# A change to a kernel

A Trainium2 kernel in Tile. Each change is traced through the code before it is run; then its result is given, and at the end why.

## The inputs

From the reference program:

~~~python
D_MODEL = 1024
BATCH = 1
SEQ = 1024
DEPTH = 1
EPS = 1e-6
Q_BLOCK = 128
H_A = 8
QK_NOPE = 128
QK_ROPE = 64
V_DIM = 128
Q_LORA = 256
KV_LORA = 128
ROPE_THETA = 10000.0
H_B = 16
KV_B = 4
GROUP = H_B // KV_B
HD_B = 64
WINDOW = 128
NUM_BUCKETS = 32
MAX_DISTANCE = 128
D_FF = 2816
CONV_W = 3
W_IN_SIZES = (Q_LORA, KV_LORA + QK_ROPE, H_B * HD_B, KV_B * HD_B, KV_B * HD_B, D_MODEL, D_MODEL)
W_IN_COLS = sum(W_IN_SIZES)
W_IN_SPLITS = tuple(int(s) for s in np.cumsum(W_IN_SIZES)[:-1])
kernel_name = "hybrid_mla_swa_gated_convffn_encoder"
_drawn_inputs = setup_inputs
def setup_inputs(seed: int = 0) -> dict:
    key = jax.random.key(seed)
    ks = jax.random.split(key, 20)
    f32 = jnp.float32
    L = DEPTH
    def nrm(k, shape, scale):
        return jax.random.normal(k, shape, f32) * scale
    def gain(k, shape):
        return 1.0 + 0.05 * jax.random.normal(k, shape, f32)
    return {
        "x": jax.random.normal(ks[0], (BATCH, SEQ, D_MODEL), f32),
        "positions": jnp.arange(SEQ, dtype=jnp.int32),
        "norm1_g": gain(ks[1], (L, D_MODEL)),
        "w_in": nrm(ks[2], (L, D_MODEL, W_IN_COLS), D_MODEL ** -0.5),
        "q_a_norm_g": gain(ks[3], (L, Q_LORA)),
        "w_q_b": nrm(ks[4], (L, Q_LORA, H_A * (QK_NOPE + QK_ROPE)), Q_LORA ** -0.5),
        "kv_a_norm_g": gain(ks[5], (L, KV_LORA)),
        "w_kv_b": nrm(ks[6], (L, KV_LORA, H_A * (QK_NOPE + V_DIM)), KV_LORA ** -0.5),
        "rel_bias": nrm(ks[7], (NUM_BUCKETS, H_B), 0.5),
        "sinks": nrm(ks[8], (L, H_B), 0.5),
        "w_out": nrm(ks[9], (L, D_MODEL, D_MODEL), D_MODEL ** -0.5),
        "norm2_g": gain(ks[10], (L, D_MODEL)),
        "w_up": nrm(ks[11], (L, D_MODEL, 2 * D_FF), D_MODEL ** -0.5),
        "conv_w": nrm(ks[12], (L, CONV_W, 2 * D_FF), CONV_W ** -0.5),
        "conv_b": nrm(ks[13], (L, 2 * D_FF), 0.02),
        "w_down": nrm(ks[14], (L, D_FF, D_MODEL), D_FF ** -0.5),
        "final_norm_g": gain(ks[15], (D_MODEL,)),
    }
def setup_inputs(seed=0):
    import zlib
    import numpy as np
    out = dict(_drawn_inputs(seed))
    spreads = {}
    factors = {'norm1_g': 6.766,
     'q_a_norm_g': 8.0,
     'kv_a_norm_g': 8.0,
     'sinks': 8.0,
     'conv_b': 22.712,
     'norm2_g': 8.0}
    for name, (base, spread) in spreads.items():
        noise = np.random.default_rng([zlib.crc32(name.encode()), seed]).standard_normal(out[name].shape)
        drawn = base * np.exp(spread * noise) if base else spread * noise
        out[name] = __import__('jax').numpy.asarray(drawn.astype(out[name].dtype))
    for name, factor in factors.items():
        out[name] = (out[name] * factor).astype(out[name].dtype)
    return out
~~~

## The kernel

This version passes the check below. Parts that the changes do not touch are left out, as marked.

~~~python
import math
from contextlib import ExitStack
import numpy as np
import concourse.bass as bass
import concourse.tile as tile
from concourse import mybir
from concourse._compat import with_exitstack
from concourse.masks import make_identity
F32 = mybir.dt.float32
BF16 = mybir.dt.bfloat16
F32R = mybir.dt.float32r
I32 = mybir.dt.int32
# ... lines 13 to 16 left out
P = 128
S = 1024
D = 1024
NT = S // P
KD = D // P
# ... lines 22 to 29 left out
KV_B = 4
HD_B = 64
# ... lines 32 to 35 left out
HQ = P // 2
BAND = HQ + 2 * WINDOW
LAT = Q_LORA + KV_LORA + ROPE
C_Q = LAT
C_K = C_Q + H_B * HD_B
C_V = C_K + KV_B * HD_B
C_GA = C_V + KV_B * HD_B
# ... lines 43 to 54 left out
SECOND = 'PE'.split()
FIRST = "PE Activation".split()
ORDER = 'b0 a0 d0 b1 a1 d1'.split()
# ... lines 58 to 64 left out
def f32(ap):
    return ap.bitcast(F32)
@with_exitstack
def encoder_layer(ctx, tc, x, positions, norm1_g, w_in, q_a_norm_g, w_q_b, kv_a_norm_g, w_kv_b,
# ... lines 69 to 74 left out
    wp = ctx.enter_context(tc.tile_pool(name="wp", bufs=1))
# ... lines 76 to 88 left out
    def weights(src, a, b, pool=None):
        raw = wp.tile([P, a, b], F32, tag="raw", bufs=2, name="raw")
        nc.sync.dma_start(raw, src)
        n = 4 if pool is None else 1
        hi = (pool or wp).tile([P, a, b], F32R, tag="whi", bufs=n, name="whi")
        lo = (pool or wp).tile([P, a, b], F32R, tag="wlo", bufs=n, name="wlo")
        nc.scalar.copy(hi, raw)
        for i in range(0, a, a // 2):
            q = slice(i, i + a // 2)
            nc.gpsimd.tensor_tensor(lo[:, q], raw[:, q], f32(hi[:, q]), op=ALU.subtract)
        return hi, lo
    def weights4(src, a, b, c):
        raw = wp.tile([P, a, b, c], F32, tag="raw", bufs=2, name="raw")
        for i in range(a):
            nc.sync.dma_start(raw[:, i], src[:, i])
        hi = wp.tile([P, a, b, c], F32R, tag="whi", bufs=4, name="whi")
        lo = wp.tile([P, a, b, c], F32R, tag="wlo", bufs=4, name="wlo")
        nc.scalar.copy(hi, raw)
        for i in range(a):
            nc.gpsimd.tensor_tensor(lo[:, i], raw[:, i], f32(hi[:, i]), op=ALU.subtract)
        return hi, lo
# ... lines 110 to 112 left out
    def split(hi, lo, src):
        nc.scalar.copy(hi, src)
        nc.vector.tensor_tensor(lo, src, f32(hi), op=ALU.subtract)
    def three(ps, terms):
        n = len(terms)
        for i, (a, b) in enumerate(terms):
            nc.tensor.matmul(ps, a, b, start=(i == 0), stop=(i == n - 1))
# ... lines 120 to 155 left out
    for j in range(2):
        ht_h.append(big([P, KD, 512], f"ht_h{j}"))
        ht_l.append(big([P, KD, 512], f"ht_l{j}"))
    with ExitStack() as p0:
        rp = p0.enter_context(tc.tile_pool(name="rp", bufs=1))
        ps = p0.enter_context(tc.tile_pool(name="ps0", bufs=1, space=PSUM))
# ... lines 162 to 164 left out
        def load_x(i):
            xts.append(rp.tile([P, D], F32, tag="xt", bufs=4, name="xt"))
            nc.sync.dma_start(xts[i], x[i * P:(i + 1) * P, :])
        def load_wl(j):
            raw = rp.tile([P, 2, LAT], F32, tag="wraw", bufs=4, padded_shape=[P, 2, 512], name="wlraw")
            nc.sync.dma_start(raw, w_in[2 * P * j:2 * P * (j + 1), :LAT].rearrange("(k p) c -> p k c", p=P))
            hi = rp.tile([P, 2, LAT], F32R, name=f"wlhi{j}")
            lo = rp.tile([P, 2, LAT], F32R, name=f"wllo{j}")
            wl.append((hi, lo, raw))
        def wl_hi(j, eng):
            hi, _, raw = wl[j]
            if eng is nc.scalar:
                eng.copy(hi, raw)
            else:
                eng.tensor_copy(hi, raw)
        def wl_lo(j, eng):
            hi, lo, raw = wl[j]
            eng.tensor_tensor(lo, raw, f32(hi), op=ALU.subtract)
        warm = ps.tile([P, 512], F32, tag="pj", bufs=4, name="warm")
        for _ in range(WARM):
# ... lines 185 to 204 left out
        def normed(i):
            xt = xts[i]
            for c in range(2 if i == 0 else 1):
                c = slice(c * 512, (c + 1) * 512) if i == 0 else slice(0, D)
                nc.vector.scalar_tensor_tensor(xt[:, c], xt[:, c], rs[i], n1row[:, c], op0=ALU.mult, op1=ALU.mult)
            pt = pts[i] = ps.tile([P, KD, P], F32, tag="pt", bufs=2, name="pt")
            for k in range(KD):
                nc.tensor.transpose(pt[:, k, :], xt[:, k * P:(k + 1) * P], ident)
        def parted(i):
            hf, tok = i // 4, slice(i % 4 * P, (i % 4 + 1) * P)
            split(ht_h[hf][:, :, tok], ht_l[hf][:, :, tok], pts.pop(i))
        pjs = {}
        def latents(i, ks=range(KD)):
            if i not in pjs:
                pjs[i] = ps.tile([P, 512], F32, tag="pj", bufs=4, name="pj")
            tok = slice(i % 4 * P, (i % 4 + 1) * P)
            for k in ks:
                wh, wlo = wl[k // 2][0][:, k % 2, :], wl[k // 2][1][:, k % 2, :]
                th, tl = ht_h[i // 4][:, k, tok], ht_l[i // 4][:, k, tok]
                for j, (a, b) in enumerate(((th, wh), (th, wlo), (tl, wh))):
# ... lines 225 to 252 left out
        for t in range(KD):
            if t < KD:
                tb_d[t] = dp.tile([2, HQ, TW], F32, name=f"tb_d{t}")
                nc.sync.dma_start(tb_d[t], tc_d[2 * t:2 * t + 2, None, :].broadcast_to([2, HQ, TW]))
        srow = row(rp, sinks, H_B, "srow")
        for j in range(2):
            rows = slice(j * HQ, (j + 1) * HQ)
# ... lines 260 to 266 left out
        def absorb_load():
            for src in (wq_v[:, 0, :, :NOPE], wq_v[:, 1, :, :NOPE], kv_w[:, :, :NOPE]):
                raw = rp.tile([P, H_A, NOPE], F32, tag="wraw", bufs=4, name="wqn")
                nc.sync.dma_start(raw, src)
                wqn.append(raw)
        def absorb_turn(h):
# ... lines 273 to 276 left out
            nc.scalar.copy(wt, pw[:, :3])
        def absorb(h):
            wt = wts.pop(h)
# ... lines 280 to 285 left out
        def rope_tables():
            pos_i = rp.tile([P, NT], I32, tag="wt", bufs=2, padded_shape=[P, 3 * P], name="pos_i")
# ... lines 288 to 298 left out
            nc.vector.tensor_scalar(kk, kk, MAGIC, None, op0=ALU.subtract)
            kh_ = rp.tile(shape, F32, name="kh_")
            nc.vector.tensor_scalar(kh_, kk, 1.0 / 4096.0, MAGIC, op0=ALU.mult, op1=ALU.add)
            nc.vector.tensor_scalar(kh_, kh_, MAGIC, 4096.0, op0=ALU.subtract, op1=ALU.mult)
            nc.vector.tensor_tensor(kk, kk, kh_, op=ALU.subtract)
# ... lines 304 to 311 left out
        def tile_step(i):
# ... lines 313 to 329 left out
            pj = pjs.pop(i)
# ... lines 331 to 342 left out
            if i >= NT - 2:
                j = slice(0, 4) if i == NT - 2 else slice(4, NT)
                kt1, kt2 = [rp.tile([P, 4, ROPE], F32, tag="jq", bufs=2, name="kt") for _ in range(2)]
# ... lines 346 to 365 left out
    def absorb_into(u, pair, pj):
        qs[u] = pair
        h, hf = u % H_A, u // H_A
        tok = slice(hf * 512, (hf + 1) * 512)
        terms = []
        for k in range(2):
            wh, wlo = [w[:, k, h % 4] for w in wqk[u // 4]]
            terms += [(wh, lt["h"][:, k, tok]), (wh, lt["l"][:, k, tok]), (wlo, lt["h"][:, k, tok])]
        three(pj, terms)
        split(pair[0], pair[1], pj)
    with ExitStack() as pa:
        ap_ = pa.enter_context(tc.tile_pool(name="ap_", bufs=1, reuse_waits="tile"))
        ps = pa.enter_context(tc.tile_pool(name="psA", bufs=1, space=PSUM, reuse_waits="tile"))
        def project(w, hf, post):
            hi, lo = w()
            pj = ps.tile([P, 512], F32, tag="pj", bufs=3, name="pj")
            tok = slice(hf * 512, (hf + 1) * 512)
            for k in range(KD):
                for j, (a, b) in enumerate(((hi, ht_h[hf]), (hi, ht_l[hf]), (lo, ht_h[hf]))):
# ... lines 385 to 389 left out
        def once(c0):
            got = []
            def w():
                if not got:
                    got.append(columns(w_in, c0, P))
# ... lines 395 to 397 left out
        def keys(g):
            w = once(C_K + g * HD_B)
            def post(pj, tok):
                if tok.start == 0:
                    for gg in (g, g + 1):
                        kws[gg] = [ap_.tile([P, S], F32R, tag="kw", bufs=4, name="kw") for _ in range(2)]
                for j in range(2):
                    kh, kl = kws[g + j]
                    a = slice(j * HD_B, (j + 1) * HD_B)
                    b = slice((1 - j) * HD_B, (2 - j) * HD_B)
                    nc.scalar.copy(kh[a, tok], pj[a, :])
                    nc.scalar.copy(kh[b, tok], pj[a, :])
                    nc.vector.tensor_tensor(kl[a, tok], pj[a, :], f32(kh[a, tok]), op=ALU.subtract)
                    nc.vector.tensor_tensor(kl[b, tok], pj[a, :], f32(kh[a, tok]), op=ALU.subtract)
            return [project(w, hf, post) for hf in range(2)]
        qss = {}
        def queries(t):
            w = once(C_Q + t * P)
            def post(pj, tok):
                hf = tok.start // 512
                qss[t, hf] = ap_.tile([P, 512 // HQ, 2, HQ], F32R, tag="qs", bufs=4, name="qs")
                for j in range(2):
                    q_ = qss[t, hf][:, :, j]
                    a = slice(j * HD_B, (j + 1) * HD_B)
                    b = slice((1 - j) * HD_B, (2 - j) * HD_B)
                    src = pj[a, :].rearrange("p (m c) -> p m c", c=HQ)
                    nc.scalar.mul(q_[a], src, HD_B ** -0.5)
                    nc.vector.scalar_tensor_tensor(q_[b], src, HD_B ** -0.5, f32(q_[a]),
                                                   op0=ALU.mult, op1=ALU.subtract)
            return [project(w, hf, post) for hf in range(2)]
        gts = {}
        def gates(t, name, c0):
            w = once(c0 + t * P)
            def post(pj, tok):
                hf = tok.start // 512
                g_ = ap_.tile([P, 512], F32, tag="g", bufs=6, name="g")
                gts[t, name, hf] = g_
                nc.vector.tensor_copy(g_, pj)
                if (name, hf) == ("a", 1):
                    for nm_, h_ in (("b", 0), ("b", 1), ("a", 0), ("a", 1)):
                        nc.scalar.activation(gts[t, nm_, h_], gts[t, nm_, h_], AF.Sigmoid)
                    for h_ in range(2):
                        nc.sync.dma_start(ga_d[t][:, h_ * 512:(h_ + 1) * 512], gts.pop((t, "a", h_)))
            return [project(w, hf, post) for hf in range(2)]
        ltiles = []
        def load_lt(n):
            while len(ltiles) < min(n, NT):
                lt_ = ap_.tile([P, c_kr], F32, tag="ob", bufs=3, padded_shape=[P, 512], name="ltile")
                nc.sync.dma_start(lt_, lat_d[len(ltiles)])
                ltiles.append(lt_)
        load_lt(1)
        vw = ap_.tile([P, NT, KV_B, 2 * HD_B], F32R, name="vw")
        def values():
            wv = [columns(w_in[4 * P * j:4 * P * (j + 1)], C_V, KV_B * HD_B) for j in range(2)]
            for i in range(NT):
                tok = slice(i % 4 * P, (i % 4 + 1) * P)
                pj = ps.tile([P, 512], F32, tag="pj", bufs=3, name="pv")
                pv = pj[:, :KV_B * HD_B]
                terms = []
                for k in range(KD):
                    wh, wlo = wv[k // 4][0][:, k % 4, :], wv[k // 4][1][:, k % 4, :]
                    th, tl = ht_h[i // 4][:, k, tok], ht_l[i // 4][:, k, tok]
                    terms += [(th, wh), (th, wlo), (tl, wh)]
                three(pv, terms)
                split(vw[:, i, :, :HD_B], vw[:, i, :, HD_B:], pv.rearrange("p (g d) -> p g d", d=HD_B))
                yield
        def rotated():
            wr = weights4(wq_v[:, :, :, NOPE:], 2, H_A, ROPE)
            def turn(*srcs):
                pt = ps.tile([P, 512], F32, tag="sc", bufs=2, name="ptq")
                for c, src in enumerate(srcs):
                    nc.tensor.transpose(pt[:, c * P:(c + 1) * P], src, ident)
                return pt.rearrange("p (c t) -> p c t", t=P)
            def turned_q(i, t1):
                pf = turn(*[t1[:, 2 * c:2 * c + 2] for c in range(4)])
                qt_ = ap_.tile([P, H_A, P], F32R, tag="qs", bufs=4, name="qt_")
                for j in range(2):
                    a = slice(j * ROPE, (j + 1) * ROPE)
                    b = slice((1 - j) * ROPE, (2 - j) * ROPE)
                    nc.scalar.copy(qt_[a, j::2], pf[a])
                    nc.vector.tensor_tensor(qt_[b, j::2], pf[a], f32(qt_[a, j::2]), op=ALU.subtract)
                nc.sync.dma_start(qr_d[i // 4][:, :, i % 4 * P:(i % 4 + 1) * P], f32(qt_))
            last = None
            parts = {}
            krr = ap_.tile([P, NT, 2, ROPE], F32, tag="qs", bufs=4, name="krr")
            for j in range(0, NT, 4):
                j = slice(j, j + 4)
                nc.gpsimd.tensor_copy(krr[:, j], kr[:, j, None, :].broadcast_to([P, 4, 2, ROPE]))
            def prep(i):
# ... lines 487 to 494 stand in the diff
                parts[i] = lh, ll
            prep(0)
            for i in range(NT):
                yield
                lh, ll = parts.pop(i)
                pj = ps.tile([P, 512], F32, tag="pj", bufs=3, name="pjr")
                pr = pj.rearrange("p (h c) -> p h c", c=ROPE)
                terms = []
                for k in range(2):
                    terms += [(lh[:, k], wr[0][:, k]), (lh[:, k], wr[1][:, k]), (ll[:, k], wr[0][:, k])]
                three(pr, terms)
                if i + 1 < NT:
                    prep(i + 1)
                if last is not None:
                    turned_q(i - 1, last)
                sh = [P, H_A, ROPE]
                t1 = ap_.tile(sh, F32, tag="g", bufs=6, name="t1")
                t2 = ap_.tile(sh, F32, tag="g", bufs=6, name="t2")
                hsh = [P, H_A, hr]
                rope(t1, pr, cosv[:, i, None, :].broadcast_to(hsh), sinv[:, i, None, :].broadcast_to(hsh), t1, t2)
                last = t1
            yield
            turned_q(NT - 1, last)
            yield
        def dense_start(j):
            if j == 1:
                for j in range(2):
                    lt[j] = big([P, H_A, 512], f"qr{j}")
                    for c in range(0, H_A, 2):
                        nc.sync.dma_start(f32(lt[j][:, c:c + 2]), qr_d[j][:, c:c + 2])
                return
            for nm_, d_ in (("h", lt_d[0]), ("l", lt_d[1])):
                lt[nm_] = big([P, 4, S], "lt_" + nm_)
                for c in range(4):
                    nc.sync.dma_start(f32(lt[nm_][:, c]), d_[:, c])
            return
            yield
        def absorb_early(u):
            raw = wp.tile([P, 2, 512], F32R, tag="raw", bufs=2, name="qearly")
            absorb_into(u, [raw[:, j] for j in range(2)], ps.tile([P, 512], F32, tag="pj", bufs=3, name="pje"))
            return
            yield
# ... lines 537 to 543 stand in the diff
                bt = bts[t] = ap_.tile([P, BAND], F32, tag="bt", bufs=2, name="bt")
                for j in range(2):
                    nc.sync.dma_start(bt[j * HQ:(j + 1) * HQ],
                                      bass.AP(tb_d[t].tensor, tb_d[t].offset + j * HQ * TW + P - 1,
                                              [[TW - 1, HQ], [1, BAND]]))
            bt = bts[t]
            flat = sts[t, n] = ap_.tile([P, 2 * BAND + 2], F32, tag="st", bufs=3, name="st")
            nm = cp.tile([P, 2], F32, tag="nm", bufs=4, name="nm")
            sm = cp.tile([P, 2], F32, tag="sm", bufs=4, name="sm")
            spans = []
            for e in range(2):
                q0 = (2 * n + e) * HQ
                k0, k1 = max(q0 - WINDOW, 0), min(q0 + HQ + WINDOW, S)
                a = 1 + e * BAND + k0 - q0 + WINDOW
                spans.append((k0, k1, a, a + k1 - k0, k0 - q0 + WINDOW))
            if n == 0:
                nc.gpsimd.memset(flat[:, 1 + BAND:1 + BAND + HQ], 0.0)
            if n == NT - 1:
                nc.gpsimd.memset(flat[:, 1 + BAND - HQ:1 + BAND], 0.0)
            ends = [spans[0][2] - 1, spans[1][3]]
            nc.gpsimd.tensor_copy(flat[:, ends[0]:ends[1] + 1:ends[1] - ends[0]],
                                  nsink[:, t:t + 1].broadcast_to([P, 2]))
            for e in range(2):
                k0, k1, a, b, c0 = spans[e]
                m = 2 * n + e
                sc = ps.tile([P, 512], F32, tag="sc", bufs=2, name="sc")
                q_ = qss[t, m // 8][:, m % 8].rearrange("p j q -> p (j q)")
                three(sc[:, :k1 - k0], [(q_, kws[g][0][:, k0:k1]), (q_, kws[g][1][:, k0:k1])])
                nc.vector.tensor_tensor_reduce(
                    out=flat[:, a:b], in0=sc[:, :k1 - k0], in1=bt[:, c0:c0 + k1 - k0], scale=-1.0,
                    scalar=nsink[:, t:t + 1], op0=ALU.add, op1=ALU.min, accum_out=nm[:, e:e + 1])
                ex = flat[:, a - 1:b] if e == 0 else flat[:, a:b + 1]
                nc.scalar.activation(ex, ex, AF.Exp, bias=nm[:, e:e + 1], scale=-1.0, accum_out=sm[:, e:e + 1])
            ri = cp.tile([P, 2], F32, tag="ri", bufs=4, name="ri")
            nc.vector.reciprocal(ri, sm)
            if 0 < n < NT - 1:
                pn = flat[:, 1:1 + 2 * BAND].rearrange("p (e c) -> p e c", e=2)
                nc.gpsimd.tensor_tensor(pn, pn, ri[:, :, None].broadcast_to([P, 2, BAND]), op=ALU.mult)
            else:
                for e in range(2):
# ... lines 584 to 595 stand in the diff
            lo, hi = int(n == 0), 4 - int(n == NT - 1)
# ... lines 597 to 614 stand in the diff
                obs[t, hf] = ap_.tile([P, 512], F32, tag="ob", bufs=3, name="ob")
# ... lines 616 to 631 stand in the diff
            for j in range(2):
                nc.vector.tensor_tensor(ob[j * HD_B:(j + 1) * HD_B, q0].rearrange("p (e q) -> p e q", q=HQ),
                                        pov[:HD_B, :, j], t2[:, :, j], op=ALU.add)
            if n == NT - 1:
                for hf in range(2):
                    ob = obs.pop((t, hf))
                    nc.vector.tensor_tensor(ob, ob, gts.pop((t, "b", hf)), op=ALU.mult)
                    nc.sync.dma_start(mb_d[t][:, hf * 512:(hf + 1) * 512], ob)
        def drain(gen):
            for _ in gen:
                pass
        rot = rotated()
        next(rot)
        for _ in values():
            next(rot, None)
        drain(rot)
        for gen in keys(0):
            drain(gen)
        q0_ = queries(0)
        drain(q0_[0])
        s1(0, 0)
        drain(q0_[1])
        def steps():
            for t in range(KD):
                gb, ga = gates(t, "b", C_GB), gates(t, "a", C_GA)
                if t < KD - 1:
                    q_ = queries(t + 1)
                    gens = [gb[0], gb[1], ga[0], q_[0], ga[1], q_[1]]
                    total = 24
                    if t % 4 == 3:
                        gens += keys((t + 1) // 2)
                        total = 32
                else:
                    gens = [dict(b=gb, a=ga, d=[dense_start(0), dense_start(1)])[c][int(i)] for c, i in ORDER] + [absorb_early(u) for u in range(PRE)]
                    total = END
                chain_ = (None for gen in gens for _ in gen)
                done, pos = 0, 0
                for n in range(NT):
                    for stage in range(3):
                        if stage == 0:
                            if n + 1 < NT:
                                s1(t, n + 1)
                            elif t + 1 < KD:
                                s1(t + 1, 0)
                        elif stage == 1:
                            s2(t, n)
                        elif n > 0:
                            s3(t, n - 1)
# ... lines 680 to 689 stand in the diff
                    if n == NT - 1:
                        drain(chain_)
# ... lines 692 to 699 stand in the diff
                pass
        drain(todo)
        s3(KD - 1, NT - 1)
    ck.close()
    c1 = ExitStack()
    cc1 = c1.enter_context(tc.tile_pool(name="cc1", bufs=1, reuse_waits="tile"))
    def sub(eng, dst, a, b):
        eng.tensor_tensor(dst, a, b, op=ALU.subtract)
    def add(eng, dst, a, b):
        eng.tensor_tensor(dst, a, b, op=ALU.add)
    x2_d = [[dp.tile([P, 512], F32, name=f"x2_d{i}_{cf}") for cf in range(2)] for i in range(NT)]
    tiles = [(0, i) for i in range(NT)] + [(1, i) for i in (6, 7, 2, 3, 0, 4, 1, 5)]
    wos = {0: [], 1: []}
    mparts = {}
    def load_mixed(n):
        cf, i = tiles[n]
        if cf == 1 and n < NT + 2:
            return
        t = [cc1.tile([P, KD, P], F32R, tag="mh", bufs=5, name="mh") for _ in range(2)]
        mparts[i] = [[t[j][:, k] for k in range(KD)] for j in range(2)]
        for j in range(2):
            if i < 4:
                nc.sync.dma_start(f32(t[j]), mx_d[0][:, i, j])
                continue
            nc.sync.dma_start(f32(t[j][:, :KD - 1]), mx_d[1][:, i - 4, j, :KD - 1])
            if cf == 0:
                mparts[i][j][KD - 1] = late_mixed[j][:, (i - 4) * P:(i - 3) * P]
            else:
                nc.sync.dma_start(f32(t[j][:, KD - 1]), mx_l[:, i - 4, j])
    wo_raw = []
    late_mixed = []
    def out_product(n, py, xt):
        cf, i = tiles[n]
        cols = slice(cf * 512, (cf + 1) * 512)
        m = mparts[i]
        terms = []
        for j, (wh, wlo) in wos[cf]:
            for k in range(2):
                mh, ml = m[0][2 * j + k], m[1][2 * j + k]
                terms += [(mh, wh[:, k]), (mh, wlo[:, k]), (ml, wh[:, k])]
        three(py, terms)
        add(nc.vector, xt, py, xt)
        nc.sync.dma_start(x2_d[i][cf], xt)
    with ExitStack() as pb:
        bp = pb.enter_context(tc.tile_pool(name="bp", bufs=1, reuse_waits="tile"))
        ps = pb.enter_context(tc.tile_pool(name="psB", bufs=1, space=PSUM, reuse_waits="tile"))
        lt_h, lt_l = lt["h"], lt["l"]
        scale = 1.0 / math.sqrt(NOPE + ROPE)
        def absorbed(u):
            pair = [bp.tile([P, 512], F32R, tag="q", bufs=4, name="q") for _ in range(2)]
            absorb_into(u, pair, ps.tile([P, 512], F32, tag="pj", bufs=1, name="pjq"))
        pes = {}
        def scores(i):
            u, qt = i // 4, i % 4
            h, qr = u % H_A, lt[u // H_A]
            qh, ql = qs[u]
            q0 = slice(qt * P, (qt + 1) * P)
            sc = ps.tile([P, S], F32, tag="sc", bufs=2, name="sc")
            for kf in range(2):
                kc = slice(kf * 512, (kf + 1) * 512)
                three(sc[:, kc], [(qh[:, q0], lt_h[:, 2, kc]), (qh[:, q0], lt_l[:, 2, kc]), (ql[:, q0], lt_h[:, 2, kc]),
                                  (qr[:, h, q0], lt_h[:, 3, kc]), (qr[:, h, q0], lt_l[:, 3, kc])])
            nm = cp.tile([P, 1], F32, tag="nmb", bufs=4, name="nmb")
            nc.vector.tensor_reduce(nm, sc, axis=AX.X, op=ALU.max, negate=True)
            nms = cp.tile([P, 1], F32, tag="nms", bufs=4, name="nms")
            nc.vector.tensor_scalar(nms, nm, scale, None, op0=ALU.mult)
            sm = cp.tile([P, 1], F32, tag="smb", bufs=4, name="smb")
            pe = pes[i] = bp.tile([P, S], F32, tag="p", bufs=3, name="p")
            nc.scalar.activation(pe, sc, AF.Exp, bias=nms, scale=scale, accum_out=sm)
            ri = cp.tile([P, 1], F32, tag="rib", bufs=4, name="rib")
            nc.vector.reciprocal(ri, sm)
            nc.gpsimd.tensor_tensor(pe, pe, ri.broadcast_to([P, S]), op=ALU.mult)
        pT = {}
        def turned(i):
            u, qt = i // 4, i % 4
            pe = pes.pop(i)
            if qt == 0:
                pT[u] = [[bp.tile([P, 4, 512], F32R, tag="pT", bufs=4, name="pT") for _ in range(2)] for _ in range(2)]
            qq = slice(qt * P, (qt + 1) * P)
            for gk in range(2):
                pt = ps.tile([P, 4, P], F32, tag="pt", bufs=2, name="pt")
                for c in range(4):
                    kcol = (gk * 4 + c) * P
                    nc.tensor.transpose(pt[:, c, :], pe[:, kcol:kcol + P], ident)
                split(pT[u][0][gk][:, :, qq], pT[u][1][gk][:, :, qq], pt)
        ocs = {}
        def weighted(u):
            th, tl = pT.pop(u)
            po = ps.tile([P, 512], F32, tag="po", bufs=1, name="po")
            terms = []
            for gk in range(2):
                for c in range(4):
                    vh, vl = ct[0][:, gk * 4 + c, :], ct[1][:, gk * 4 + c, :]
                    terms += [(vh, th[gk][:, c, :]), (vh, tl[gk][:, c, :]), (vl, th[gk][:, c, :])]
            three(po, terms)
            oh_, ol_ = [bp.tile([P, 512], F32R, tag="oc", bufs=2, name="oc") for _ in range(2)]
            split(oh_, ol_, po)
            ocs[u] = oh_, ol_
        def mixed(u):
            h, hf = u % H_A, u // H_A
            tok = slice(hf * 512, (hf + 1) * 512)
            oh_, ol_ = ocs.pop(u)
            pj = ps.tile([P, 512], F32, tag="pj", bufs=1, name="pjo")
            wh, wlo = wv[0][:, h, :], wv[1][:, h, :]
            three(pj, [(wh, oh_), (wh, ol_), (wlo, oh_)])
# ... lines 805 to 809 left out
            if u == ni // 4 - 1:
                late_mixed.extend([cc1.tile([P, 512], F32R, tag="tt", bufs=2, name="late") for _ in range(2)])
                add(nc.vector, mbt, mbt, gat)
                nc.scalar.copy(late_mixed[0], mbt)
# ... lines 814 to 818 left out
            nc.scalar.copy(gat.bitcast(F32R), mbt)
            sub(nc.gpsimd, mbt.bitcast(F32R), mbt, gat)
            for j, src in enumerate((gat, mbt)):
# ... lines 822 to 829 left out
        split(ct[0], ct[1], cv)
        wvr = wp.tile([P, H_A, VD], F32, tag="raw", bufs=2, name="wvr")
        nc.sync.dma_start(wvr, kv_w[:, :, NOPE:])
        wv = [bp.tile([P, H_A, VD], F32R, name=f"wv{j}") for j in range(2)]
        nc.scalar.copy(wv[0], wvr)
        nc.gpsimd.tensor_tensor(wv[1], wvr, f32(wv[0]), op=ALU.subtract)
# ... lines 836 to 840 left out
            out_product(n, ps.tile([P, S], F32, tag="sc", bufs=2, name="pyb")[:, :512], xt)
            load_mixed(n + 2)
        for i in range(ni):
# ... lines 844 to 855 left out
            if i in (ni - 16, ni - 14, ni - 12, ni - 7):
                j = len(wos[0])
                wos[0].append((j, columns(w_out[2 * P * j:2 * P * (j + 1)], 0, 512)))
# ... lines 859 to 861 left out
            if i == ni - 1:
                for j in range(2):
                    wo_raw.append(wp.tile([P, 2, 512], F32, tag="raw", bufs=2, name="wo_raw"))
# ... lines 865 to 877 left out
    def operand(shape, src, eng):
        pair = ring[0] % 2
        ring[0] += 1
        t = wp.tile([P, 2] + shape, F32R, tag=("whi", "wlo")[pair], bufs=4, name="op")
        nc.scalar.copy(t[:, 0], src)
# ... lines 883 to 893 left out
                a = wp.tile([P, S], F32, tag="raw", bufs=2, name="ra")
                w = wp.tile([P, D], F32, tag="raw", bufs=2, name="rw")
            elif f == 1:
                a = wp.tile([P, S], F32, tag="whi", bufs=4, name="ra")
                w = wp.tile([P, D], F32, tag="wlo", bufs=4, name="rw")
            else:
                a = dpool["raw"].tile([P, S], F32, tag="ra", bufs=6, name="ra")
                w = dpool["raw"].tile([P, D], F32, tag="rw", bufs=6, name="rw")
# ... lines 902 to 906 left out
    def operand2(src, eng):
# ... lines 908 to 913 left out
        nc.scalar.copy(t[:, 0], src)
# ... lines 915 to 964 left out
    def preps(f):
# ... lines 966 to 973 left out
        if f == 0:
            wv_, sp_ = [dpool["xp"].tile([P, KD, P], F32, tag="xt", bufs=3, name="wu") for _ in range(2)]
# ... lines 976 to 1001 left out
    first = [0, 0, 1] + [0] * 5 + [1] * 6
    todo = (p for g in [(next(gens[f]) for f in first)] + gens[2:] for p in g)
    todo2 = (p for group in groups for p in preps2(group))
    ready = []
    def operand_next():
        p = next(todo, None)
        if p is not None:
            ready.append(p)
# ... lines 1010 to 1014 left out
        return ready.pop(0)
    bxs, byz = {}, {}
    c3 = ExitStack()
    ps = c3.enter_context(tc.tile_pool(name="psC", bufs=1, space=PSUM, reuse_waits="tile"))
    with ExitStack() as pc:
# ... lines 1020 to 1024 left out
        def second(i, xt, end=False):
# ... lines 1026 to 1030 left out
            pt = ps.tile([P, KD, P], F32, tag="pt", bufs=3, name="pt")
            for k in range(KD):
                nc.tensor.transpose(pt[:, k], hn[:, k * P:(k + 1) * P], ident)
            turns[i] = pt
            q = slice(i % 4 * P, (i % 4 + 1) * P)
            def put(c, src, eng):
                hi, lo = hs[c][:, 0, :, q], hs[c][:, 1, :, q]
                nc.scalar.copy(hi, src)
                sub(eng, lo, src, f32(hi))
# ... lines 1040 to 1042 left out
            if i < 4:
                put(B11, pt[:, :4], nc.vector)
                put(B21, pt[:, 4:], nc.vector)
            elif not end:
                put(B22, pt[:, 4:], nc.vector)
            if (i + 4) % NT not in turns:
                return
            p0, p1 = turns.pop(i % 4), turns.pop(i % 4 + 4)
            b11, b21, b12, b22 = p0[:, :4], p0[:, 4:], p1[:, :4], p1[:, 4:]
            c12 = part()
            nc.scalar.copy(c12, b12)
# ... lines 1054 to 1067 left out
        waiting = []
        xts = {}
        def load_x(n):
# ... lines 1071 to 1074 left out
            cols = slice(cf * 512, (cf + 1) * 512)
            nc.sync.dma_start(xt[:, cols], x[i * P:(i + 1) * P, cols])
        def late_weights():
            wo_late = hq.tile([P, 4, 2, 512], F32, tag="hs", bufs=3, name="wo_late")
            for j in (2, 3):
                wo_raw.append(wo_late[:, j])
                nc.sync.dma_start(wo_raw[j], w_out[2 * P * j:2 * P * (j + 1), 512:].rearrange("(k p) c -> p k c", p=P))
        def rest(n):
# ... lines 1083 to 1089 left out
            if n == NT - 1:
                n2row.append(row(cc, norm2_g, D, "n2row"))
            if n == NT:
                for j in range(4):
                    hi = wp.tile([P, 2, 512], F32R, tag="whi", bufs=4, name="whi")
                    lo = wp.tile([P, 2, 512], F32R, tag="wlo", bufs=4, name="wlo")
                    nc.scalar.copy(hi, wo_raw[j])
                    sub(nc.vector, lo, wo_raw[j], f32(hi))
                    wos[1].append((j, (hi, lo)))
                hs.extend([hq.tile([P, 2, 4, 512], F32R, tag="hs", bufs=3, name=f"hs{j}") for j in range(4, 7)])
            xt = xts.pop(n)
            out_product(n, ps.tile([P, 512], F32, tag="py", bufs=2, name="py"), xt[:, cf * 512:(cf + 1) * 512])
            if cf == 1:
                if waiting:
                    second(*waiting.pop())
                waiting.append((i, xt))
# ... lines 1106 to 1112 left out
        ready += [next(todo) for _ in range(3)]
        second(*waiting.pop(), True)
        for f in (0, 1):
            bxs[f] = ps.tile([P, 512], F32, tag="py", bufs=2, name="bx")
        byz[0] = ps.tile([P, 2, 512], F32, tag="pt", bufs=3, name="byz")
        for bank, j, c in ((bxs[0], 0, B11), (bxs[1], 1, B11), (byz[0][:, 0], 0, B21)):
            product(bank, ready.pop(j), c, True)
        ready += [next(todo) for _ in range(5)]
    c1.close()
    with ExitStack() as pd:
        dd = pd.enter_context(tc.tile_pool(name="dd", bufs=1, reuse_waits="tile"))
        dpool["dd"] = dd
        ready += [next(todo) for _ in range(LEAD - len(ready))]
        def conv(c, f):
            if f == NF - 1:
                t = wp.tile([P, S], F32, tag="whi", bufs=4, name="t")
# ... lines 1129 to 1136 left out
        def kept(bank):
            t = dd.tile([P, 512], F32, tag="k", bufs=4, name="k")
            nc.scalar.copy(t, bank)
            return t
        T0h, T1h = slice(0, 512), slice(512, S)
        def unit(f):
            if f not in bxs:
                bxs[f] = ps.tile([P, 512], F32, tag="py", bufs=2, name="bx")
                product(bxs[f], operand_next(), B11, True)
            if f not in byz:
                byz[f] = ps.tile([P, 2, 512], F32, tag="pt", bufs=3, name="byz")
                product(byz[f][:, 0], operand_next(), B21, True)
            bx, by, bz = bxs.pop(f), byz[f][:, 0], byz.pop(f)[:, 1]
# ... lines 1150 to 1164 left out
            nc.scalar.copy(cv[:, T0h], bx)
# ... lines 1166 to 1169 left out
            else:
                last_act.append(tg)
# ... lines 1172 to 1176 left out
    with ExitStack() as pe_:
        for name in ("op", "x2", "part", "raw"):
            dpool[name] = pe_.enter_context(tc.tile_pool(name="d_" + name, bufs=1, reuse_waits="tile"))
        ps = pe_.enter_context(tc.tile_pool(name="psE", bufs=1, space=PSUM, reuse_waits="tile"))
        next(todo2)
        x2 = [dpool["x2"].tile([P, D], F32, name=f"x2_{i}") for i in range(NT)]
        for _ in range(2):
# ... lines 1184 to 1189 left out
        late = {}
        halves = (slice(0, 512), slice(512, D))
        def finish_first(i, c):
            y = dpool["raw"].tile([P, D], F32, tag="ra", bufs=6, name="y")
            part, b = [cp.tile([P, 1], F32, tag=t_, bufs=4, name=t_) for t_ in ("ssr", "ssb")]
            nc.scalar.activation(y[:, halves[c]], x2[i][:, halves[c]], AF.Square, accum_out=part)
            nc.vector.tensor_scalar(b, part, 1.0 / D, EPS, op0=ALU.mult, op1=ALU.add)
            nc.gpsimd.tensor_tensor(x2[i][:, halves[c]], x2[i][:, halves[c]], fgrow[:, halves[c]], op=ALU.mult)
            late[i] = y, b
        def finish(i, c):
            y, b = late.pop(i)
            part = cp.tile([P, 1], F32, tag="ss", bufs=4, name="ss5")
            nc.scalar.activation(y[:, halves[c]], x2[i][:, halves[c]], AF.Square, accum_out=part)
# ... lines 1203 to 1206 left out
            nc.vector.scalar_tensor_tensor(y[:, halves[c]], x2[i][:, halves[c]], r2, fgrow[:, halves[c]],
                                           op0=ALU.mult, op1=ALU.mult)
            nc.scalar.mul(y[:, halves[1 - c]], x2[i][:, halves[1 - c]], r2)
# ... lines 1210 to 1212 left out
        for gi, group in enumerate(groups):
# ... lines 1214 to 1216 left out
            for bank, phase, outs in phases:
                up_ = phase in (0, 1, 3)
                opers = []
                for pair in group:
                    next(todo2, None)
                    opers.append(ready2.pop((phase, pair)))
# ... lines 1223 to 1225 left out
                for j, tp in turns_:
# ... lines 1227 to 1229 left out
                    tok = slice(tp * P, (tp + 1) * P)
                    for n, (l_, r_) in enumerate(((a[:, 0, tok], w[:, 0]), (a[:, 0, tok], w[:, 1]),
# ... lines 1232 to 1234 left out
                for tp in range(4):
                    b_ = banks[bank, tp]
                    i = outs[0] * 4 + tp
                    cols = slice(outs[1] * 512, (outs[1] + 1) * 512)
# ... lines 1239 to 1259 left out
def kernel(**inputs):
# ... lines 1261 to 1267 left out
    for name, a in given.items():
        arrays[f"in_{name}_dram"] = a
        args.append(nc.dram_tensor(f"in_{name}_dram", a.shape, mybir.dt.from_np(a.dtype), kind="ExternalInput").ap())
    for i, (shape, dtype) in enumerate(_OUTS):
        dt = mybir.dt.from_np(np.dtype(dtype))
        args.append(nc.dram_tensor(f"out_{i}_dram", shape, dt, kind="ExternalOutput").ap())
# ... lines 1274 to 1278 left out
~~~

## The check

Each version is built for the chip and then run in the instruction-level simulator with its race detector on. The run must end, and the outputs must be finite and agree with the reference within bounds. A version can fail by a data race, a semaphore race, a deadlock, NaN or inf, wrong values, a read of memory that it has not written, or a refusal by the build. The simulator fills memory that was never written with NaN and refuses most reads of bytes that still belong to an earlier tile. Tile gives a tile its slot at its first write; tiles of one tag take their slots in the order in which the code first writes them, while other ready work may be reordered; a deadlock over slots is found when the kernel is built. The race detector takes semaphore waits and drains, with what follows from them, as order. Queue order serves between TensorE's matmuls and transposes, except in the row-tile case below; on another engine it does not order a compute instruction's write after an earlier compute instruction's read, whatever the distance. It also counts as data races, when nothing orders them, two engines on one PSUM bank and 32-partition quadrant, reads included; two matmuls from different row tiles of one tiling mode into one bank and quadrant; and two Pool instructions in which different Q7 cores both read or both write the same 16 partitions, the cores being counted from each operand's start partition. A wait on an engine's compute instruction covers its earlier compute instructions. Most reads of SBUF or PSUM bytes last written under another tensor's name are refused, padding included.

## Change 1, to the kernel above

~~~diff
--- before.py
+++ after.py
@@ -487,8 +487,8 @@
                 tok = slice(i * P, (i + 1) * P)
                 load_lt(i + 3)
                 pq = turn(*[ltiles[i][:, c * P:(c + 1) * P] for c in range(3)], krr[:, i])
-                lh = ap_.tile([P, 4, P], F32R, tag="pth", bufs=2, name="lth")
-                ll = ap_.tile([P, 4, P], F32R, tag="ptl", bufs=2, name="ltl")
+                lh = ap_.tile([P, 4, P], F32R, tag="pth", bufs=2, padded_shape=[P, 6, P], name="lth")
+                ll = ap_.tile([P, 4, P], F32R, tag="ptl", bufs=2, padded_shape=[P, 6, P], name="ltl")
                 split(lh, ll, pq)
                 nc.sync.dma_start(lt_d[0][:, :, tok], f32(lh))
                 nc.sync.dma_start(lt_d[1][:, :, tok], f32(ll))
@@ -537,7 +537,6 @@
         bts = {}
         obs = {}
         sts = {}
-        pts_ = {}
         def s1(t, n):
             g = t // 2
             if n == 0:
@@ -584,12 +583,10 @@
                     _, _, a, b, _ = spans[e]
                     nc.gpsimd.tensor_tensor(flat[:, a:b], flat[:, a:b], ri[:, e:e + 1].broadcast_to([P, b - a]),
                                             op=ALU.mult)
-        vds = {}
-        def halves(g, u):
-            vd = vds[g, u] = ap_.tile([P, 2, 2, 2 * HD_B], F32R, tag="vd", bufs=4, name="vd")
-            for h in range(2):
-                for r in range(2):
-                    nc.gpsimd.tensor_copy(vd[r * HQ:(r + 1) * HQ, :, h], vw[h * HQ:(h + 1) * HQ, 2 * u:2 * u + 2, g])
+        pths = [[ap_.tile([P, 6, P], F32R, tag=t, bufs=2, name=t) for t in ("pth", "ptl")] for _ in range(2)]
+        for w in pths[0] + pths[1]:
+            nc.gpsimd.memset(f32(w[HQ:, 0]), 0.0)
+            nc.gpsimd.memset(f32(w[:HQ, 5]), 0.0)
         def s2(t, n):
             st = sts.pop((t, n))
             pt = ps.tile([P, 8, P], F32, tag="pt", bufs=1, name="ptw")
@@ -597,18 +594,13 @@
             for i, c in enumerate((0, 1, 3, 4, 2)):
                 if lo <= i < hi or i == 4:
                     nc.tensor.transpose(pt[:, i], st[:, 1 + c * P:1 + (c + 1) * P], ident)
-            pth = ap_.tile([P, 4, P], F32R, tag="pth", bufs=2, name="pth")
-            ptl = ap_.tile([P, 4, P], F32R, tag="ptl", bufs=2, name="ptl")
-            ptx = ap_.tile([P, 2, P], F32R, tag="ptx", bufs=2, name="ptx")
-            split(pth[:, lo:hi], ptl[:, lo:hi], pt[:, lo:hi])
-            for e in range(2):
-                if (e, n) not in ((0, NT - 1), (1, 0)):
-                    a, b = slice(e * HQ, (e + 1) * HQ), slice((1 - e) * HQ, (2 - e) * HQ)
-                    nc.scalar.copy(ptx[a, e], pt[a, 4])
-                    nc.vector.tensor_tensor(ptx[b, e], pt[a, 4], f32(ptx[a, e]), op=ALU.subtract)
-            pts_[t, n] = pth, ptl, ptx
+            pth, ptl = pths[n % 2]
+            split(pth[:, 1 + lo:1 + hi], ptl[:, 1 + lo:1 + hi], pt[:, lo:hi])
+            if n < NT - 1:
+                split(pth[:HQ, 0], ptl[:HQ, 0], pt[:HQ, 4])
+            if n > 0:
+                split(pth[HQ:, 5], ptl[HQ:, 5], pt[HQ:, 4])
         def s3(t, n):
-            pth, ptl, ptx = pts_.pop((t, n))
             g = t // 2
             hf, nn = n // 4, n % 4
             if nn == 0:
@@ -616,16 +608,11 @@
             ob = obs[t, hf]
             q0 = slice(nn * P, (nn + 1) * P)
             po = ps.tile([P, 512], F32, tag="po", bufs=1, name="po")
-            both, first, second = slice(0, 2 * P), slice(0, P), slice(P, 2 * P)
-            terms = [(both, vw[:, n, g, :], w[:, 1:3]) for w in (pth, ptl)]
-            if n > 0:
-                terms += [(first, vw[:, n - 1, g, :], w[:, 0]) for w in (pth, ptl)]
-                terms.append((second, vds[g, (n - 1) // 2][:, (n - 1) % 2, 1], ptx[:, 1]))
-            if n < NT - 1:
-                terms += [(second, vw[:, n + 1, g, :], w[:, 3]) for w in (pth, ptl)]
-                terms.append((first, vds[g, (n + 1) // 2][:, (n + 1) % 2, 0], ptx[:, 0]))
-            for i, (to, v, w) in enumerate(terms):
-                nc.tensor.matmul(po[:, to], v, w, start=i == 0, stop=i == len(terms) - 1)
+            terms = []
+            for c in range(max(n - 1, 0), min(n + 2, NT)):
+                blocks = [slice(1, 6, 4), slice(2, 4), slice(0, 5, 4)][c - n + 1]
+                terms += [(vw[:, c, g, :], w[:, blocks]) for w in pths[n % 2]]
+            three(po[:, :2 * P], terms)
             pov = po[:, :2 * P].rearrange("p (e j q) -> p e j q", j=2, q=HQ)
             t2 = ap_.tile([HD_B, 2, 2, HQ], F32, tag="t2", bufs=2, name="t2")
             nc.scalar.copy(t2, pov[HD_B:])
@@ -680,10 +667,6 @@
                         elif t > 0:
                             s3(t - 1, NT - 1)
                         pos += 1
-                        if stage == 2:
-                            late = t * NT + n - NT - 4
-                            if late >= 0 and late % 2 == 0 and late % (2 * NT) < NT and late // (2 * NT) < KV_B - 1:
-                                halves(late // (2 * NT) + 1, late % (2 * NT) // 2)
                         while done < math.ceil(total * pos / 24):
                             next(chain_, None)
                             done += 1
@@ -692,8 +675,6 @@
                     if (t, n) == (KD - 1, ABS):
                         wqk[0] = absorbing(0)
                     yield t, n
-        for u in range(NT // 2):
-            halves(0, u)
         todo = steps()
         with tc.manual_schedule(engines={mybir.EngineType.PE}):
             while next(todo) != (KD - 1, MANUAL):
~~~

### Trace

1. Hunks in order.
 - `prep`: the `lth`/`ltl` tiles keep shape [P,4,P] and tags `pth`/`ptl` with bufs=2. They gain `padded_shape=[P, 6, P]`.
 - The `pts_` dictionary goes.
 - `vds`/`halves` (tag `vd`, 4 slots) go. In their place, at body level, come `pths`, two pairs of [P,6,P] F32R tiles in tags `pth`/`ptl`, with eight Pool memsets of half-blocks 0 and 5.
 - `s2`: writes go to `pths[n % 2]`, in blocks 0..5. Tag `ptx` goes.
 - `s3`: three key chunks, each with a strided pair of blocks, go through `three` into `po[:, :2*P]`.
 - `steps`: the `halves` calls go.
 - The start-up `halves(0, u)` loop goes.

2. Block algebra. BAND = 64 + 256 = 320, and chunk c of `flat` starts at column 1 + 128c. The transposes use order (0,1,3,4,2). So `pt[:,0]` is e0 against key tile n-1, `pt[:,1]` is e0 against n, `pt[:,2]` is e1 against n, and `pt[:,3]` is e1 against n+1. `pt[:,4]` holds in rows 0..63 e0 offsets 256..319, the first half of tile n+1. Its rows 64..127 hold e1 offsets 0..63, the second half of tile n-1. Blocks 1..4 of `w` take `pt[:,0..3]`. Block 0 takes the top half over a zero bottom, and block 5 takes the bottom half under a zero top.

3. Are the `s3` pairs right? For c = n-1, `slice(1, 6, 4)` gives 1 and 5, e0 and e1 on tile n-1. For c = n, `slice(2, 4)` gives 2 and 3. For c = n+1, `slice(0, 5, 4)` gives 0 and 4. The output columns are e0, then e1. The partition halves match the key rows, so the values agree with the old terms. The old code multiplied the half terms through `vds`, with values and residuals arranged differently, but both express hi plus lo.

4. Edges. n=0: the range is c = 0..1, indices 1 and 2, reading blocks 2,3,0,4. `lo`=1 writes blocks 2..4 and `n < NT - 1` writes block 0, so all are written. n=3: all six blocks are written and read. n=7: c = 6,7 reads 1,5,2,3. `hi`=3 writes 1..3 and `n > 0` writes the half of 5. No unwritten block is read.

5. Could `s2` overwrite a pair before `s3` reads it? At step n, stage 1 writes `pths[n % 2]` and stage 2 runs `s3(t, n-1)` on the other pair. At (t+1, 0), `s2` writes pair 0 while `s3(t, 7)` reads pair 1. `s2(t+1, 1)` is issued after that. The order is right in the text, and Tile derives the write-after-read waits from accesses to the same tile.

6. Operands. The memsets are Pool on SBUF, starting at partitions 64 and 0, with no PSUM involved. The matmul's moving side is two runs of 128 columns, 256 in all, within one bank. The accumulation group is one chain of at most 6 matmuls, with `start` only on the first. Whether the builder minds an f32-view memset feeding an F32R matmul operand is not settled by the printed lines; the Trainium skill does not say. The `f32(...)` DMA writes into `lt` are a different producer.

7. Slots of tags `pth` and `ptl`. Each has bufs=2. Three groups of tiles could want them: `pths[0]`, `pths[1]`, and the eight `lth`/`ltl` tiles of `prep(0)`..`prep(7)`. Which group is first written first?
 - The list `pths = [[ap_.tile(...)...]]` and `nc.gpsimd.memset(f32(w[HQ:, 0]), 0.0)` stand at body level between `s1` and `s2`. They run when Python reaches them.
 - `rotated` is a generator function. Its body, with `prep(0)`, does not run at the `def`. It runs at `next(rot)`, under `rot = rotated()`, which stands after the definition of `s3`.
 So the memsets are traced first. The tile of `pths[0]` takes slot 0 of `pth`, that of `pths[1]` takes slot 1, and `ptl` fills the same way. Only then does `split(lh, ll, pq)` make the first write of `lth` number 0.

8. When does a `pths` slot free? A release depends on all accessors of the tile. The accessors of `pths[0]` run to `s3(7, 6)`, those of `pths[1]` to `s3(KD - 1, NT - 1)`, the very last call. So `lth` number 0 needs `s3(7, 6)` to have finished. In the old code the `pth` tiles were drawn inside `s2`, after all eight `lth` tiles, and each lived for one step, so this cycle could not arise.

9. Can the scheduler reach `s3(7, 6)` while `lth` 0 waits, since other ready work may be reordered?
 - The first `split` gives `lh, ll` for `terms` in the `rotated` loop. The matmuls into `pjr` (tag `pj`, bufs=3) read `lh[:, k]`, so they wait too.
 - Tiles of one tag are first written in code order. The `pj` tiles of `keys(0)` and `queries(0)` come after the `pjr` tiles, because `drain(rot)` precedes `keys(0)`. They cannot be first written before `pjr` number 0.
 - `s1(0, 0)` reads `kws` and `qss`, both filled by `post` from those later `pj` tiles. Without them there are no scores, no `s2` and no `s3`.
 - The `sc` tag gives a second link. The `ptq` tile of `prep(0)` holds a slot until `split(lh, ll, pq)` reads it, `prep(1)` takes the other, and the score tiles share that tag.
 The chain is: `lth` 0 waits for release of `pths[0]`, which waits for `s3(7, 6)`, then `s1`, then keys and queries, then `pj` order, then `pjr` 0, then `lth` 0. It closes.

10. Does the padding help? `padded_shape=[P, 6, P]` makes `lth` the same size as `pths` in the slot. It adds no slot, and bufs stays 2 on both sides. The cycle is about counts and lifetimes, so it stands.

11. Space. Removed are four `vd` slots of 2048 bytes and two `ptx` slots of 1024 bytes, 10240 in all. Added are four slots growing by 1024 bytes, 4096 in all. The sum falls. Dropping `halves` removes only reads of `vw`; the remaining reads of `vw` in `s3` are TensorE ones, ordered by data.

12. Weighing. The arithmetic, edge tiles, pair alternation and PSUM grouping hold. The f32-view memset is a small open question. The slot cycle of steps 7 to 9 does not depend on timing: two long-lived tiles occupy both slots of each tag before the `lth`/`ltl` tiles that their own consumers need. The forecast is that scheduling finds no way forward, and the build reports a deadlock over slots.

Verdict before the run: it deadlocks (chance of passing: 6 in 100).

### Result

The version deadlocked.

~~~text
DeadlockException: Deadlock detected!
Tile raw_1770 (needed by I-1771, InstDMACopy from kernel.py::91) is waiting for a slot of tag 'raw' (without tag= or offset=, a tile's tag is its name) of pool 'wp' (bufs=2); all of that tag's slots are held by raw_1513, raw_1621.
Tile whi_1515 (needed by I-1517, InstTensorCopy from kernel.py::95) is waiting for a slot of tag 'whi' (without tag= or offset=, a tile's tag is its name) of pool 'wp' (bufs=4); all of that tag's slots are held by whi_1438, whi_896, whi_921, whi_928.
Tile st_1716 (needed by I-1719, InstTensorCopy from kernel.py::563) is waiting for a slot of tag 'st' (without tag= or offset=, a tile's tag is its name) of pool 'ap_' (bufs=3); all of that tag's slots are held by st_1553, st_1604, st_1656.
Tile lth_913 (needed by I-915, InstTensorCopy from kernel.py::114) is waiting for a slot of tag 'pth' of pool 'ap_' (bufs=2); all of that tag's slots are held by pth_881, pth_883.
Tile ptq_1023 (needed by I-1024, InstMatmult from kernel.py::469) is waiting for a slot of tag 'sc' of pool 'psA' (bufs=2); all of that tag's slots are held by ptq_908, ptq_969.
Tile ltile_1086 (needed by I-1087, InstDMACopy from kernel.py::446) is waiting for a slot of tag 'ob' of pool 'ap_' (bufs=3); all of that tag's slots are held by ltile_1021, ltile_906, ltile_967.
Tile bt_2562 (needed by I-2563, InstDMACopy from kernel.py::545) is waiting for a slot of tag 'bt' (without tag= or offset=, a tile's tag is its name) of pool 'ap_' (bufs=2); all of that tag's slots are held by bt_1550, bt_2044.
If the tiles on a line above must be live at the same time, raise bufs= for their tag or give some of them another tag.
  line 1255, in kernel: with tile.TileContext(nc, schedule_with_timeline_sim=True) as tc:
~~~

## Trying a fix

Steps 7 to 9 found it: `lth_913` waits on tag `pth` (bufs=2), held by `pth_881` and `pth_883`, the two `pths` tiles. A repair must make their first writes follow every `prep`; after `drain(rot)` that holds without more slots.

~~~diff
--- before.py
+++ after.py
@@ -584,8 +584,4 @@
                     nc.gpsimd.tensor_tensor(flat[:, a:b], flat[:, a:b], ri[:, e:e + 1].broadcast_to([P, b - a]),
                                             op=ALU.mult)
-        pths = [[ap_.tile([P, 6, P], F32R, tag=t, bufs=2, name=t) for t in ("pth", "ptl")] for _ in range(2)]
-        for w in pths[0] + pths[1]:
-            nc.gpsimd.memset(f32(w[HQ:, 0]), 0.0)
-            nc.gpsimd.memset(f32(w[:HQ, 5]), 0.0)
         def s2(t, n):
             st = sts.pop((t, n))
@@ -633,4 +629,8 @@
             next(rot, None)
         drain(rot)
+        pths = [[ap_.tile([P, 6, P], F32R, tag=t, bufs=2, name=t) for t in ("pth", "ptl")] for _ in range(2)]
+        for w in pths[0] + pths[1]:
+            nc.gpsimd.memset(f32(w[HQ:, 0]), 0.0)
+            nc.gpsimd.memset(f32(w[:HQ, 5]), 0.0)
         for gen in keys(0):
             drain(gen)
~~~

All eight `lth` and `ltl` tiles now take their slots first and free them after their matmuls and DMAs; the long-lived pairs come next, before the first `s2` call. `s2` and `s3` look `pths` up when called, so the later assignment serves. Slot counts and space stay as they were. The remaining risk is a fault hidden by the deadlock, chiefly the f32-view memset of an F32R matmul operand. Chance of passing: 83 in 100.

The patched version passed the check.

The run confirms that the order of first writes closed the cycle and that the deadlock hid no second fault for this check; the patched version was not run on a chip. It cures the fault and keeps the whole change. It gives up clearing the half-blocks ahead of the rotated phase. "Must" is too strong: the message also offers more `bufs` or another tag. The padding alone was not tested.

## Why change 1 failed

The rule is that a slot is given at a tile's first write and freed after its last access. The first half is in the stated check; the second is Tile's release of a tile after all its accessors, as in step 8, and the message's list of held slots agrees with it. Before the change, the `pth` tile was drawn inside `s2`, later than every `lth`, and was read last by the `s3` of the same query tile.

On a chip. The build stops while the instructions are being ordered, so no program exists and nothing reaches a chip.

The trace in hindsight. The forecast was right, and by the real cause. Steps 7 to 9 decided it, and step 9 also foresaw the two `ptq` tiles that hold `sc`. Step 1 is loose in one place: the pair of blocks for `c = n` is `slice(2, 4)`, which is contiguous and not strided. The open doubt of step 6, the f32-view memset before an F32R matmul operand, is settled for the check, because the patched version keeps those memsets and passes. That same pass supports the new block layout on this check's inputs.

To carry over. When a change makes per-step tiles persistent in a tag that another phase also uses, find where Python first writes them relative to generator bodies. If they fill every slot until the end, any other tile of that tag that their own consumers depend on must be written before them, or the tag needs more slots or one of the groups another tag.
